# A change to a kernel

A Trainium2 kernel in Tile. Each change is traced through the code before it is run; then its result is given, and at the end why.

## The inputs

From the reference program:

~~~python
D_MODEL = 1024
BATCH = 1
SEQ = 512
DEPTH = 2
GRID_W = 64
CTX_LEN = 256
N_BRANCH = 4
BRANCH_W = D_MODEL // 2
HEAD_DIM = 64
A_HEADS = BRANCH_W // HEAD_DIM
A_KV = 2
W_HEADS = BRANCH_W // HEAD_DIM
W_KV = 2
WINDOW = 128
Q_BLOCK = 128
B_GROUPS = 4
B_GROUP_W = BRANCH_W // B_GROUPS
CHUNK = 128
M_HEADS = 4
M_HD = BRANCH_W // M_HEADS
M_CHUNK = 128
CONV_W = 3
ROPE_THETA = 10000.0
EPS = 1e-6
IN_LAYOUT = (
    ('a_q', A_HEADS * HEAD_DIM), ('a_k', A_KV * HEAD_DIM), ('a_v', A_KV * HEAD_DIM), ('a_gate', BRANCH_W),
    ('w_q', W_HEADS * HEAD_DIM), ('w_k', W_KV * HEAD_DIM), ('w_v', W_KV * HEAD_DIM), ('w_gate', BRANCH_W),
    ('g_u', BRANCH_W), ('g_v', BRANCH_W), ('g_gate', BRANCH_W),
    ('m_qkv', 3 * BRANCH_W), ('m_i', 2 * M_HEADS), ('m_f', 2 * M_HEADS), ('m_o', BRANCH_W), ('m_gate', BRANCH_W),
    ('merge', N_BRANCH * D_MODEL),
)
D_IN = sum(size for _, size in IN_LAYOUT)
kernel_name = 'hybrid_prefix_dit_block'
def setup_inputs(seed: int = 0) -> dict:
    key = jax.random.key(seed)
    ks = jax.random.split(key, 24)
    f32 = jnp.float32
    def nrm(k, shape, s):
        return jax.random.normal(k, shape, f32) * s
    return {
        'x': nrm(ks[0], (BATCH, SEQ, D_MODEL), 1.0),
        'c': nrm(ks[1], (BATCH, D_MODEL), 1.0),
        'ctx': nrm(ks[2], (BATCH, CTX_LEN, D_MODEL), 1.0),
        'c_ctx': nrm(ks[3], (D_MODEL,), 1.0),
        'w_mod': nrm(ks[4], (DEPTH, D_MODEL, 3 * D_MODEL), 0.2 * D_MODEL ** -0.5),
        'b_mod': nrm(ks[5], (DEPTH, 3 * D_MODEL), 0.02),
        'g_pre': 1.0 + nrm(ks[6], (DEPTH, D_MODEL), 0.02),
        'g_post': 1.0 + nrm(ks[7], (DEPTH, D_MODEL), 0.02),
        'w_in': nrm(ks[8], (DEPTH, D_MODEL, D_IN), D_MODEL ** -0.5),
        'a_q_norm': 1.0 + nrm(ks[9], (DEPTH, HEAD_DIM), 0.02),
        'a_k_norm': 1.0 + nrm(ks[10], (DEPTH, HEAD_DIM), 0.02),
        'w_sink': nrm(ks[11], (DEPTH, W_HEADS), 0.5),
        'sg_ln_g': 1.0 + nrm(ks[12], (DEPTH, BRANCH_W), 0.02),
        'sg_ln_b': nrm(ks[13], (DEPTH, BRANCH_W), 0.02),
        'sg_w': nrm(ks[14], (DEPTH, B_GROUPS, CHUNK, CHUNK), CHUNK ** -0.5),
        'sg_b': 1.0 + nrm(ks[15], (DEPTH, B_GROUPS, CHUNK), 0.1),
        'm_conv': nrm(ks[16], (DEPTH, CONV_W, 3 * BRANCH_W), CONV_W ** -0.5),
        'm_b_i': nrm(ks[17], (DEPTH, 2, M_HEADS), 0.1),
        'm_b_f': jnp.linspace(3.0, 6.0, M_HEADS, dtype=f32) + nrm(ks[18], (DEPTH, 2, M_HEADS), 0.1),
        'm_norm': 1.0 + nrm(ks[19], (DEPTH, BRANCH_W), 0.02),
        'w_branch': nrm(ks[20], (DEPTH, N_BRANCH, BRANCH_W, D_MODEL), BRANCH_W ** -0.5),
        'w_out': nrm(ks[21], (DEPTH, D_MODEL, D_MODEL), D_MODEL ** -0.5),
    }
def setup_inputs(seed=0):
    import zlib
    import numpy as np
    out = dict(_drawn_inputs(seed))
    spreads = {}
    factors = {'ctx': 4.364,
     'c_ctx': 4.592,
     'g_pre': 8.0,
     'g_post': 8.0,
     'a_q_norm': 8.0,
     'a_k_norm': 8.0,
     'w_sink': 8.0,
     'sg_ln_g': 8.0,
     'sg_ln_b': 8.0,
     'sg_b': 5.68,
     'm_b_i': 8.0,
     'm_norm': 8.0}
    for name, (base, spread) in spreads.items():
        noise = np.random.default_rng([zlib.crc32(name.encode()), seed]).standard_normal(out[name].shape)
        drawn = base * np.exp(spread * noise) if base else spread * noise
        out[name] = jnp.asarray(drawn.astype(out[name].dtype))
    for name, factor in factors.items():
        out[name] = (out[name] * factor).astype(out[name].dtype)
    return out
~~~

## The kernel

This version passes the check below. Parts that the changes do not touch are left out, as marked.

~~~python
from contextlib import ExitStack
import numpy as np
import concourse.bass as bass
import concourse.tile as tile
from concourse import mybir
from concourse._compat import with_exitstack
F32 = mybir.dt.float32
F32R = mybir.dt.float32r
AF = mybir.ActivationFunctionType
ALU = mybir.AluOpType
AX = mybir.AxisListType
PSUM = bass.MemoryType.PSUM
DRAM = bass.MemoryType.DRAM
D = 1024
KT = 8
XT = 4
NT = 6
NTOK = 768
SEQ = 512
EPS = 1e-6
NEG = -1.0e30
UW = 2176
# ... lines 23 to 45 left out
IN_UNITS = _in_units()
UNIT_POS = {n: i for i, n in enumerate([n for n in IN_UNITS if n != "a_kv"])}
MERGE0 = 6672
OFF = 250
RATIO = ((1.5, 1.3, 1.5), (1.2, 0.4, 1.5))
N2, N3 = 1, 1
LEAD = (2,4)
LAG = 26.0
SIDE_UNITS = ([(0, i) for i in range(8, 12)] + [(1, i) for i in range(8)], [(1, i) for i in range(8, 12)])
SIDE_FROM = (30, 10)
SIDE_RATE = (0.8, 0.6)
SIDE_K = 1
AFTER = {(0, 6): "g_v0", (0, 7): "g_v1", (2, 0): "g_u0", (2, 3): "g_u1"}
FILL_ORDER = (
# ... lines 60 to 63 left out
SPOTS = [{} if "g_v0" in f.split() else AFTER for f in FILL_ORDER]
GROUPS = (((4, 5, 0, 1), (2, 3)), ((0, 1), (2, 3)))
EARLY = [(l, int(n[1]), int(n[3])) for l in range(2) for n in FILL_ORDER[l].split() if n[0] == "t"]
WHOLE = [(l, b, j) for l in range(2) for b in range(4) for j in range(KT) if (l, b, j // 2) not in EARLY]
@with_exitstack
def tile_hybrid_block(ctx, tc, A, out):
    nc = tc.nc
    sy, act, dve, pool, pe = nc.sync, nc.scalar, nc.vector, nc.gpsimd, nc.tensor
    const = ctx.enter_context(tc.tile_pool(name="const", bufs=1))
    xtp = ctx.enter_context(tc.tile_pool(name="xt", bufs=1))
    wp = ctx.enter_context(tc.tile_pool(name="w", bufs=2))
    bigp = ctx.enter_context(tc.tile_pool(name="big", bufs=4))
    mp = ctx.enter_context(tc.tile_pool(name="m", bufs=8))
    vp = ctx.enter_context(tc.tile_pool(name="v", bufs=2))
    tp = ctx.enter_context(tc.tile_pool(name="t", bufs=2))
    yp = ctx.enter_context(tc.tile_pool(name="y", bufs=8))
    ps_s = ctx.enter_context(tc.tile_pool(name="ps_s", bufs=2, space=PSUM))
    ps_b = ctx.enter_context(tc.tile_pool(name="ps_b", bufs=1, space=PSUM))
    ps_d = ctx.enter_context(tc.tile_pool(name="ps_d", bufs=3, space=PSUM))
    dp = ctx.enter_context(tc.tile_pool(name="dram", bufs=1, space=DRAM))
    def S():
        return ps_s.tile([128, 1024], F32, tag="s", name="s")
    def B():
        return ps_b.tile([128, 512], F32, tag="b", name="b")
    def DB():
        return ps_d.tile([128, 512], F32, tag="d", name="d")
    def BIG(shape, dt=F32):
        return bigp.tile(shape, dt, tag="big", name="big")
    def M(n=768, dt=F32):
        return mp.tile([128, n], dt, tag="m", name="m")
    def V6(shape, dt=F32):
        return vp.tile(shape, dt, tag="v", name="v")
    def T1():
        return tp.tile([128, 256], F32, tag="t1", name="t1", bufs=7)
    def ST():
        return tp.tile([128, 512], F32, tag="st", name="st", bufs=3)
    def XS(p=128, n=256):
        return tp.tile([p, n], F32, tag="xs", name="xs", bufs=4)
    def YD(n):
        return yp.tile([128, n], F32, tag="yd", name="yd")
    def YX(n):
        return yp.tile([128, n], F32, tag="yx", name="yx", bufs=12)
    def G48(n=48):
        return yp.tile([128, n], F32, tag="g", name="g", bufs=3)
    def v3(ap, k):
        return ap.rearrange("p (k n) -> p k n", k=k)
    def bc(ap, shape):
        return ap.to_broadcast(shape)
    def rd(ap):
        return ap.bitcast(F32)
    def ctile(name, shape):
        return const.tile(shape, F32, tag=name, name=name)
    cT = const.tile([128, KT, 2], F32, tag="cT", name="cT")
    act.dma_start(out=cT, in_=A["c_both"])
    cth = const.tile([128, KT, 2], F32, tag="cth", name="cth")
# ... lines 119 to 121 left out
    dve.tensor_scalar(cH, cT, 0.5, None, op0=ALU.mult)
    id_raw = ST()[:, :128]
    act.dma_start(out=id_raw, in_=A["c_ident"])
    ident_r = const.tile([128, 128], F32R, tag="ident", name="ident")
# ... lines 126 to 131 left out
    for i in range(2):
        dve.reduce_sum(out=sel[:, i:i + 1], in_=ident[:, i:128:32], axis=AX.X)
    mask, tri = ctile("mask", [128, 2, 128]), ctile("tri", [128, 2, 128])
    cosT, sinT = ctile("cosT", [128, XT, 64]), ctile("sinT", [128, XT, 64])
    ones = const.tile([128, 128], F32, tag="ones", name="ones")
    dve.memset(ones, 1.0)
    mhalf = const.tile([128, 8], F32, tag="mhalf", name="mhalf")
    dve.memset(mhalf, -0.5)
    FIRST = ["a_kv", "a_q0"]
    FILL = [f.split() for f in FILL_ORDER]
    BRANCHES = (0, 1, 3, 2)
    stream = []
    for l in range(2):
        stream += [("in", l, n) for n in FIRST + FILL[l][:1]] + [None] * (len(FILL[l]) - 1)
        for bi, b in enumerate(BRANCHES):
            for j in range(KT):
                if (l, b, j // 2) not in EARLY:
                    stream.append(("br", l, b, j))
                elif j % 2 == 0:
                    stream.append(("bp", l, b, j // 2))
                if (bi, j) in SPOTS[l]:
                    stream.append(("in", l, SPOTS[l][bi, j]))
        stream += [("out", l, i) for _ in GROUPS[l] for i in range(4)]
    def src_of(d):
        if d[0] == "in":
            if d[2] == "a_kv":
                return A["w_akv"][d[1]], 2176
            if d[2][0] == "t":
                return A["w_mg"][EARLY.index((d[1], int(d[2][1]), int(d[2][3])))], 2048
            return A["w_in"][d[1], UNIT_POS[d[2]]], 2048
        if d[0] == "br":
            return A["w_br"][WHOLE.index(d[1:])], 1536
        if d[0] == "bp":
            return A["w_bp"][EARLY.index(d[1:])], 1024
        return A["w_out"][d[1], d[2]], 2048
    ready = {}
    state = {"next": 0}
    def start_load(i):
        src, n = src_of(stream[i])
        hn = n // 2
        def half(j):
            raw = wp.tile([128, UW // 2], F32, tag="wr", name="wr", bufs=3)
            sy.dma_start(out=raw[:, :hn], in_=src[:, j * hn:(j + 1) * hn])
            return raw[:, :hn]
        raws = [half(j) for j in range(2)] if i < 2 else [None, None]
        def split(halves=(0, 1)):
            if 0 in halves:
                ready[i] = tuple(wp.tile([128, UW], F32R, tag=t, name=t) for t in ("wh", "wl"))
            wh, wl = ready[i]
            for j in halves:
                raw = raws[j] if i < 2 else half(j)
                sl = slice(j * hn, (j + 1) * hn)
                act.copy(wh[:, sl], raw)
                dve.tensor_sub(wl[:, sl], raw, rd(wh[:, sl]))
        return split
    def emit_load(i):
        start_load(i)()
    def take(d, ahead=1):
        i = state["next"]
        assert stream[i] == d, (stream[i], d)
        state["next"] = i + 1
        for j in range(i, i + 1 + ahead):
            if j < len(stream) and j not in ready and stream[j] is not None:
                emit_load(j)
        return ready[i]
    def mm(o, l, r, start, stop):
        pe.matmul(o, l, r, start=start, stop=stop)
    modc, sums = {}, {}
    gates = [dp.tile([2, D], F32, name=f"gates{l}") for l in range(2)]
    gate_g, gate_c = {}, {}
    def side(units):
        def load(l, i, half):
            raw = wp.tile([128, UW // 2], F32, tag="wr", name="wr", bufs=3)[:, :1024]
            sy.dma_start(out=raw, in_=A["w_mod"][l, i][:, half * 1024:half * 1024 + 1024])
            return v3(raw, 4)
        sums = None
        for l, i in units:
            ns = 2 if l == 0 or i < 8 else 1
            for half in range(2):
                raw = load(l, i, half)
                yield
                if half == 0:
                    if sums is not None:
                        side_sums(*sums)
                    acc = [T1() for _ in range(ns)]
                    sums = (l, i, acc)
                for k in range(4):
                    kk = 4 * half + k
                    for s in range(ns):
                        if kk == 0:
                            dve.tensor_scalar(acc[s], raw[:, k, :], cH[:, kk, s:s + 1], None, op0=ALU.mult)
                        else:
                            dve.scalar_tensor_tensor(out=acc[s], in0=raw[:, k, :], scalar=cH[:, kk, s:s + 1],
                                                     in1=acc[s], op0=ALU.mult, op1=ALU.add)
                    if k % SIDE_K == SIDE_K - 1 and k < 3:
                        yield
        yield
        side_sums(*sums)
    def side_sums(l, i, acc):
        ns = len(acc)
        pc = DB()
        for s in range(ns):
            for h in range(2):
                mm(pc[:, 2 * s + h:2 * s + h + 1], acc[s][:, h * 128:h * 128 + 128], ones[:, 0:1], True, True)
        if (l, i) in ((1, 0), (0, 8), (1, 8)):
            n = 16 if i == 0 else 8
            raw = const.tile([128, 2, n], F32, tag=f"sums{n}", name="sums", bufs=1)
            bcol = const.tile([128, n], F32, tag=f"bcol{n}", name="bcol", bufs=1)
            gcol = const.tile([128, 8], F32, tag="gcol", name="gcol", bufs=2)
            sy.dma_start(out=bcol, in_=A["b_col"][l][:, 0:16] if n == 16 else A["b_col"][l][:, 16:24])
            sy.dma_start(out=gcol, in_=A["g_pre"][l] if n == 16 else A["g_pcol"][l])
            sums[l, i // 8] = (raw, bcol, gcol)
        raw, bcol, gcol = sums[l, i // 8]
        c = 2 * i if i < 8 else 2 * i - 16
        act.copy(raw[:, :ns, c:c + 2], pc[:, :2 * ns].rearrange("p (s h) -> p s h", s=ns))
        if i == 7:
            dve.tensor_add(raw, raw, bc(bcol.rearrange("p (o n) -> p o n", o=1), [128, 2, 16]))
            mc = modc[l] = const.tile([128, KT, 4], F32, tag="modc", name="modc", bufs=2)
            rv = raw.rearrange("p s (j h) -> p j s h", h=2)
            dve.tensor_copy(mc[:, :, 2:4], rv[:, :, :, 0])
            dve.scalar_tensor_tensor(out=mc[:, :, 0:2], in0=rv[:, :, :, 1], scalar=1.0,
                                     in1=bc(gcol.rearrange("p (n o) -> p n o", o=1), [128, 8, 2]),
                                     op0=ALU.add, op1=ALU.mult)
        elif i == 11:
            raw = raw[:, :ns, :]
            for op, t in ((ALU.add, bcol), (ALU.mult, gcol)):
                dve.tensor_tensor(out=raw, in0=raw, in1=bc(t.rearrange("p (o n) -> p o n", o=1), [128, ns, 8]), op=op)
            pt = DB()
            pe.transpose(pt[:8 * ns, :128], raw.rearrange("p s n -> p (s n)"), ident)
            rows = T1()[:8 * ns, :128]
            act.copy(rows, pt[:8 * ns, :128])
            sy.dma_start(out=gates[l][:ns].rearrange("s (n c) -> (s n) c", n=8), in_=rows)
    def load_gates(l, i):
        if i % 2 == 0:
            g = gate_g[l, i // 2] = M(512)
            sy.dma_start(out=g, in_=bc(gates[l][0:1, i * 256:i * 256 + 512], [128, 512]))
        if l == 0:
            gate_c[i] = XS()
            sy.dma_start(out=gate_c[i], in_=bc(gates[l][1:2, i * 256:i * 256 + 256], [128, 256]))
    def rstd(r, ss, n, cnt, eps, post=1.0):
        dve.tensor_scalar(r, ss, 1.0 / cnt, eps, op0=ALU.mult, op1=ALU.add)
        pool.tensor_tensor(out=r, in0=r, in1=mhalf[:, :n], op=ALU.pow)
        if post != 1.0:
            dve.tensor_scalar(r, r, post, None, op0=ALU.mult)
        return r
    xT = {}
    def new_xT():
        xT["h"] = xtp.tile([128, KT, NTOK], F32R, tag="xh", name="xh")
        xT["l"] = xtp.tile([128, KT, NTOK], F32R, tag="xl", name="xl")
    spare = {}
    def load_mod(i):
        src = A["w_mod"][0, i]
        parts = {2: ((wp, "wh", UW, 8),), 3: ((wp, "wl", UW, 8),), 4: ((vp, "v", 1536, 6), (mp, "m", 768, 2)),
                 5: ((vp, "v", 1536, 6), (mp, "m", 768, 2)),
                 6: ((mp, "m", 768, 3), (mp, "m", 768, 3), (mp, "m", 768, 2))}.get(i, ((bigp, "big", 3072, 8),))
        w = []
        for p, tag, size, n in parts:
            raw = spare.pop(i, None)
            if raw is None:
                raw = p.tile([128, size], F32, tag=tag, name=tag)
            k = len(w)
            sy.dma_start(out=raw[:, :n * 256], in_=src[:, k * 256:(k + n) * 256])
            w += [raw[:, q * 256:q * 256 + 256] for q in range(n)]
        return w
    held = {}
    def prologue():
        bcol = const.tile([128, 16], F32, tag="bcol16", name="bcol", bufs=1)
        gp = const.tile([128, KT], F32, tag="gpre", name="gpre")
        b1 = const.tile([128, KT], F32, tag="b1", name="b1")
        mc = modc[0] = const.tile([128, KT, 4], F32, tag="modc", name="modc", bufs=2)
        for t, src in ((bcol, A["b_col"][0][:, 0:16]), (gp, A["g_pre"][0]), (cosT, A["c_cos"]), (sinT, A["c_sin"]),
                       (mask, A["c_mask"]), (tri, A["c_tri"])):
            pool.dma_start(out=t, in_=src)
        dve.tensor_scalar(b1, bcol[:, 1:16:2], 1.0, None, op0=ALU.add)
        new_xT()
        xx = []
        pm, rows = [], {}
        def sums_of(j):
            ps = pm[j % len(pm)]
            for k in range(KT):
                q = 32 * (k % 4)
                mm(ps[q:q + 32, :256], cP[:, k, :], wm[j][k], k < 4, k >= 4)
        def rows_of(j):
            rows[j] = T1()
            act.copy(rows[j], pm[j % len(pm)][:, :256])
        def column(j):
            ps = pm[j % len(pm)]
            for h in range(2):
                mm(ps[:, 256 + 2 * h:258 + 2 * h], rows[j][:, h * 128:h * 128 + 128], sel, True, True)
            dve.tensor_scalar(mc[:, j, 2:4], ps[:, 256:258], bcol[:, 2 * j:2 * j + 1], None, op0=ALU.add)
            dve.tensor_scalar(mc[:, j, 0:2], ps[:, 258:260], b1[:, j:j + 1], gp[:, j:j + 1],
                              op0=ALU.add, op1=ALU.mult)
        def xa(t):
            return xx[t // 3][:, t % 3, :]
        def squares(t):
            ss = YD(2)
            for h in range(2):
                jk = ST()
                act.activation(jk, xa(t)[:, h * 512:(h + 1) * 512], AF.Square, accum_out=ss[:, h:h + 1])
            s1, r = YD(1), YD(1)
            pool.tensor_tensor(out=s1, in0=ss[:, 0:1], in1=ss[:, 1:2], op=ALU.add)
            pool.tensor_scalar(r, s1, 1.0 / 1024.0, EPS, op0=ALU.mult, op1=ALU.add)
            pool.tensor_tensor(out=r, in0=r, in1=mhalf[:, :1], op=ALU.pow)
            return r
        def turned(t, r):
            dve.tensor_scalar(xa(t), xa(t), r[:, 0:1], None, op0=ALU.mult)
            ps = S()
            for j in range(KT):
                pe.transpose(ps[:, j * 128:(j + 1) * 128], xa(t)[:, j * 128:(j + 1) * 128], ident)
            return ps
        def back(t, ps):
            act.copy(xa(t)[:, 0:384], ps[:, 0:384])
            dve.tensor_copy(xa(t)[:, 384:1024], ps[:, 384:1024])
        def channels(j):
            tmp = M(768)
            js = slice(j * 128, j * 128 + 128)
            for c, o, n, v in ((0, 0, 3, xx[0][:, :, js]), (0, 3, 1, xx[1][:, 0:1, js]), (1, 4, 2, xx[1][:, 1:3, js])):
                act.activation(tmp[:, o * 128:(o + n) * 128].rearrange("p (t q) -> p t q", t=n), v, AF.Identity,
                               bias=mc[:, j, 2 + c:3 + c], scale=mc[:, j, c:c + 1])
            dve.tensor_copy(xT["h"][:, j, :], tmp)
            dve.tensor_sub(xT["l"][:, j, :], tmp, rd(xT["h"][:, j, :]))
        def warm(n):
            for _ in range(n):
                mm(pm[0][:, 256:512], ident, cP.rearrange("p k n -> p (k n)"), True, True)
        with tc.manual_schedule(engines={mybir.EngineType.PE, mybir.EngineType.Activation, mybir.EngineType.DVE, mybir.EngineType.SP}):
            wm = [load_mod(0)]
            for i in range(2):
                xx.append(BIG([128, 3, D]))
                for t in range(3 * i, 3 * i + 3):
                    sy.dma_start(out=xa(t), in_=A["x"][t] if t < XT else A["ctx"][t - XT])
            split0 = start_load(0)
            wm += [load_mod(i) for i in range(1, 4)]
            wm += [load_mod(i) for i in range(4, 7)]
            pm += [B()]
            sums_of(0)
            wm.append(load_mod(7))
            split1 = start_load(1)
            done = []
            r = squares(0)
            warm(1)
            for t in range(NT):
                warm(2)
                done.append(turned(t, r))
                if t + 1 < NT:
                    r = squares(t + 1)
                if t == 0:
                    rows_of(0)
                if t > 0:
                    back(t - 1, done[t - 1])
            column(0)
            split0((0,))
            back(NT - 1, done[NT - 1])
            wh, wl = take(("in", 0, "a_kv"), 0)
            w = held["w"] = v3(wh[:, :8 * 272], 8), v3(wl[:, :8 * 272], 8)
            s2, s3 = S(), S()
            acc = [DB(), DB(), DB(), s2[:, 0:512], s2[:, 512:1024]]
            pm += [s3[:, 0:512], s3[:, 512:1024]]
            sums_of(1)
            channels(0)
            rows_of(1)
            column(1)
            split0((1,))
            for j in range(KT):
                for i, (ps, t) in enumerate(zip(acc, TILES)):
                    if i == 2:
                        if j + 2 < KT:
                            sums_of(j + 2)
                        if j + 1 < KT:
                            channels(j + 1)
                        if j + 2 < KT:
                            rows_of(j + 2)
                        if j in (5, 6):
                            split1((j - 5,))
                    if i == 4 and j + 2 < KT:
                        column(j + 2)
                    tok_step(ps, w, 272, t, j)
        for ps, t in zip(acc, TILES):
            held[t] = ps
    TOK_US = 2.65
    def in_unit(l, name):
        n = 272 if name == "a_kv" else 256
        wh, wl = take(("in", l, name), 0 if name == "a_q0" else 1)
        return v3(wh[:, :8 * n], 8), v3(wl[:, :8 * n], 8)
    def tok_mm(w, n, t):
        ps = DB()
        for k in range(KT):
            tok_step(ps, w, n, t, k)
        return ps
    def tok_step(ps, w, n, t, k):
        wh, wl = w
        ts = slice(t * 128, t * 128 + 128)
        h, lo = xT["h"][:, k, ts], xT["l"][:, k, ts]
        mm(ps[:, :n], h, wh[:, k, :n], k == 0, False)
        mm(ps[:, :n], h, wl[:, k, :n], False, False)
        mm(ps[:, :n], lo, wh[:, k, :n], False, k == KT - 1)
    SEGX, SEGC = slice(0, SEQ), slice(SEQ, NTOK)
    def seg_mm(wh, wl, mh, ml, nk, seg):
        ps = DB()
        n = seg.stop - seg.start
        for k in range(nk):
            mm(ps[:, :n], wh(k), mh(k)[:, seg], k == 0, False)
            mm(ps[:, :n], wh(k), ml(k)[:, seg], False, False)
            mm(ps[:, :n], wl(k), mh(k)[:, seg], False, k == nk - 1)
        return ps[:, :n]
    def xh_k(k):
        return xT["h"][:, k, :]
    def xl_k(k):
        return xT["l"][:, k, :]
    def x_seg(w, c, seg):
        wh, wl = w
        cs = slice(c * 128, c * 128 + 128)
        return seg_mm(lambda k: wh[:, k, cs], lambda k: wl[:, k, cs], xh_k, xl_k, KT, seg)
    def seg_us(seg, passes=24):
        return passes * 0.217 * (seg.stop - seg.start) / 512.0
    def rope_tables(g):
        tab = M(512).rearrange("p (s t d) -> p s t d", s=2, t=XT)
        gv = bc(g.rearrange("p (o d) -> p o d", o=1), [128, XT, 64])
        dve.tensor_mul(tab[:, 0], cosT, gv)
        dve.tensor_mul(tab[:, 1], sinT, gv)
        return tab[:, 0], tab[:, 1]
    def evacuate(ps, nh, g):
        n = nh * 64
        e, a = T1()[:, :n], T1()[:, :n]
        act.copy(e, ps[:, :n])
        r = None
        if g is not None:
            act.activation(a, ps[:, :n], AF.Square)
            ss = YD(4)[:, :nh]
            dve.tensor_reduce(out=ss, in_=a.rearrange("p (h d) -> p h d", h=nh), op=ALU.add, axis=AX.X)
            r = rstd(YD(4)[:, :nh], ss, nh, 64.0, EPS)
        return e, a, r
    def rotate(ear, nh, t, g, tabs, copies):
        e, a, r = ear
        shape = [128, nh, 64]
        ev, av = (z.rearrange("p (h d) -> p h d", h=nh) for z in (e, a))
        if r is not None:
            dve.tensor_mul(ev, ev, bc(r.rearrange("p (h o) -> p h o", o=1), shape))
        if t < XT:
            dve.tensor_mul(av, ev, bc(tabs[0][:, t:t + 1, :], shape))
            dve.tensor_mul(ev, ev, bc(tabs[1][:, t:t + 1, :], shape))
            dve.tensor_add(av[:, :, 0:32], av[:, :, 0:32], ev[:, :, 32:64])
            dve.tensor_add(av[:, :, 32:64], av[:, :, 32:64], ev[:, :, 0:32])
            ev, e = av, a
        elif g is not None:
            dve.tensor_mul(ev, ev, bc(g.rearrange("p (o d) -> p o d", o=1), shape))
        st = ST()
        sv = st.rearrange("p (h s d) -> p h s d", h=nh, s=2 * copies)
        f = e.rearrange("p (h o d) -> p h o d", h=nh, o=1).to_broadcast([128, nh, copies, 64])
        act.copy(sv[:, :, 0:copies, :].bitcast(F32R), f)
        dve.tensor_sub(sv[:, :, copies:, :].bitcast(F32R), f, sv[:, :, 0:copies, :])
        return st
    def turn(st, dst, mark, done):
        pt = DB().bitcast(F32R)
        for h in range(4):
            pe.transpose(pt[:, h * 128:(h + 1) * 128], st[:, h * 128:(h + 1) * 128].bitcast(F32R), ident_r)
        act.copy(dst, v3(pt, 4))
        if mark is not None:
            done.add(mark)
    stage2, stage3 = [], []
    def drain(n2, n3):
        while len(stage3) > n3:
            turn(*stage3.pop(0))
        while len(stage2) > n2:
            f, rest = stage2.pop(0)
            stage3.append((f(),) + rest)
    def idle_drain():
        drain(max(0, len(stage2) - 1), max(0, len(stage3) - 1))
    TILES = (4, 5, 0, 1, 2, 3)
    def q_unit(l, name, g, dst, nq, mark, done):
        w = in_unit(l, name)
        qT = BIG([128, 4, NTOK], F32R)
        dst.append(qT)
        tabs = rope_tables(g) if g is not None else (cosT, sinT)
        tiles = [t for t in TILES if t < nq]
        for t in tiles:
            ps = tok_mm(w, 256, t)
            drain(N2, N3)
            ear = evacuate(ps, 4, g)
            stage2.append((lambda ear=ear, t=t: rotate(ear, 4, t, g, tabs, 1),
                           (qT[:, :, t * 128:(t + 1) * 128], mark if t == tiles[-1] else None, done)))
            yield TOK_US + 0.44
    def kv_unit(l, name, g, kT, Vt, after=None):
        w = held.pop("w", None) or in_unit(l, name)
        tabs = rope_tables(g) if g is not None else (cosT, sinT)
        for t in TILES:
            ps = held.pop(t) if t in held else tok_mm(w, 272 if name == "a_kv" else 256, t)
            drain(N2, N3)
            pv = ps[:, 128:256].rearrange("p (h d) -> p h d", h=2)
            act.copy(Vt[:, t, :, 0:64], pv)
            dve.tensor_sub(Vt[:, t, :, 64:128], pv, rd(Vt[:, t, :, 0:64]))
            if after is not None:
                after(t, ps)
            ear = evacuate(ps, 2, g)
            stage2.append((lambda ear=ear, t=t: rotate(ear, 2, t, g, tabs, 2),
                           (kT[:, :, t * 128:(t + 1) * 128], None, None)))
            yield TOK_US + 0.44
    def gate_unit(l, b, i, sgd, segs):
        w = in_unit(l, f"gate{b}_{i}")
        for c in range(2):
            for seg in segs:
                ps = x_seg(w, c, seg)
                idle_drain()
                n = seg.stop - seg.start
                th = ST()
                act.activation(th[:, :n], ps, AF.Tanh, scale=0.5)
                dve.scalar_tensor_tensor(out=th[:, :n], in0=th[:, :n], scalar=1.0, in1=ps,
                                         op0=ALU.add, op1=ALU.mult)
                sy.dma_start(out=sgd[b, 2 * i + c][:, seg], in_=th[:, :n])
                yield seg_us(seg)
    def early_unit(l, name, thd, segs):
        b, i = int(name[1]), int(name[3])
        wh, wl = take(("in", l, name))
        for c in range(2):
            mh, ml = (v3(w[:, c * 1024:c * 1024 + 1024], 8) for w in (wh, wl))
            for seg in segs:
                ps = seg_mm(lambda k: mh[:, k, :], lambda k: ml[:, k, :], xh_k, xl_k, KT, seg)
                idle_drain()
                n = seg.stop - seg.start
                th = ST()
                act.activation(th[:, :n], ps, AF.Tanh, scale=0.5)
                sy.dma_start(out=thd[b, 2 * i + c][:, seg], in_=th[:, :n])
                yield seg_us(seg)
    def mo_unit(l, i, omd, nq):
        w = in_unit(l, f"m_o{i}")
        g = T1()
        sy.dma_start(out=g, in_=bc(A["m_norm"][l, :, i * 256:i * 256 + 256], [128, 256]))
        for t in range(nq):
            ps = tok_mm(w, 256, t)
            idle_drain()
            th = T1()
            act.activation(th, ps[:, :256], AF.Tanh, scale=0.5)
            dve.scalar_tensor_tensor(out=th, in0=th, scalar=1.0, in1=g, op0=ALU.add, op1=ALU.mult)
            sy.dma_start(out=omd[2 * i:2 * i + 2, :, t * 128:(t + 1) * 128].rearrange("h p d -> p h d"), in_=v3(th, 2))
            yield TOK_US
    def m_unit(l, i, zd, res):
        taps = res["taps"]
        w = in_unit(l, f"m{i}")
        for c in range(2):
# ... lines 570 to 572 left out
            for seg in segs:
                ps = x_seg(w, c, seg)
                idle_drain()
                n = seg.stop - seg.start
                zz = ST()[:, :n]
                act.activation(zz, ps, AF.Copy, scale=taps[:, j, 1:2])
                dve.scalar_tensor_tensor(out=zz[:, 1:], in0=ps[:, :n - 1], scalar=taps[:, j, 0:1],
# ... lines 580 to 586 left out
            if r == 2:
                res["done"].add(("M", h))
    def gelu2(dst, ps, acc=None):
        e, sq = T1(), T1()
        act.copy(e, ps)
        act.activation(sq, ps, AF.Square, scale=float(np.sqrt(0.044715)))
        dve.scalar_tensor_tensor(out=sq, in0=sq, scalar=1.0, in1=e, op0=ALU.add, op1=ALU.mult)
        act.activation(sq, sq, AF.Tanh, scale=float(np.sqrt(2.0 / np.pi)))
        dve.scalar_tensor_tensor(out=dst, in0=sq, scalar=1.0, in1=e, op0=ALU.add, op1=ALU.mult, accum_out=acc)
    def spatial(l, ydram, nq, tails, res):
        if res is not None:
# ... lines 598 to 600 left out
            grab(res, "v6")
            rows = V6([128, 2, 768])
            ra, rb = rows[:, 0, :], rows[:, 1, :]
        else:
# ... lines 605 to 611 left out
        sgb = const.tile([128, 4], F32, tag="sgb", name="sgb")
        sy.dma_start(out=sgb, in_=A["sg_b"][l])
        V = BIG([128, NT, 512])
        vsum = const.tile([128, NT, 2], F32, tag="vsum", name="vsum")
# ... lines 616 to 627 left out
        for i in range(2):
            w = in_unit(l, f"g_u{i}")
            for t in range(nq):
# ... lines 631 to 639 left out
                dst = ydram[2, 2 * i:2 * i + 2, :, t * 128:(t + 1) * 128]
                tails.append(lambda v=v, dst=dst: turn_out(v, dst))
                yield TOK_US + 0.22
            if i == 1 and res is not None:
# ... lines 644 to 648 left out
    def turn_out(v, dst):
        pt = DB()
        for g in range(2):
            pe.transpose(pt[:, g * 128:(g + 1) * 128], v[:, g * 128:(g + 1) * 128], ident)
        ys = T1()
        act.mul(ys, pt[:, :256], 0.5)
        sy.dma_start(out=dst.rearrange("g p t -> p g t"), in_=v3(ys, 2))
    def spatial_norm(v, vs, lng, lnb):
        nmu = YD(1)
        dve.tensor_add(nmu, vs[:, 0:1], vs[:, 1:2])
        dve.tensor_scalar(nmu, nmu, -1.0 / 512.0, None, op0=ALU.mult)
        ss = YD(1)
        jk = ST()
        act.activation(jk, v, AF.Square, bias=nmu[:, 0:1], accum_out=ss)
        r = rstd(YD(1), ss, 1, 512.0, 4.0 * EPS)
        dve.scalar_tensor_tensor(out=v, in0=v, scalar=nmu[:, 0:1], in1=lng, op0=ALU.add, op1=ALU.mult)
        dve.scalar_tensor_tensor(out=v, in0=v, scalar=r[:, 0:1], in1=lnb, op0=ALU.mult, op1=ALU.add)
    def spatial_mix(v, sgw, sgb):
        ps = DB()
        for g in range(4):
            gs = slice(g * 128, (g + 1) * 128)
            mm(ps[:, gs], sgw[g], v[:, gs], True, True)
        for g in range(4):
            gs = slice(g * 128, (g + 1) * 128)
            act.activation(v[:, gs], ps[:, gs], AF.Identity, bias=sgb[:, g:g + 1])
    def attend_scores(qT, kv, kT, hl, pair, mode, sc, sink, sums):
        is_x = pair[0] < XT
        Ps = []
        for t in pair:
# ... lines 678 to 687 left out
            else:
# ... lines 689 to 693 left out
                if len(loc) == 3:
                    pieces.append((512, loc[2] * 128, 128))
                n = 256 + 128 * len(loc)
            for (pc, kc, cn) in pieces:
# ... lines 698 to 713 left out
            P = M(n)
            act.activation(P, ps[:, :n], AF.Exp, bias=nm[:, 0:1], scale=sc, accum_out=sm)
            if sink is not None:
                es = YX(1)
                act.activation(es, sink[1], AF.Exp, bias=nm[:, 0:1])
                dve.tensor_add(sm, sm, es)
            Ps.append((P, cols))
            yield 0.0011 * n
        return Ps
    def attend_values(Ps, Vt, kv, pair, mode, yT, hl):
# ... lines 724 to 734 left out
        pv = B()
        done = 0
        total = sum(len(g) for g in groups)
        for g in groups:
# ... lines 739 to 750 left out
            for (j, q0, nq) in g:
                oc = slice(q0 * 128, (q0 + nq) * 128)
                ic = slice(o, o + nq * 128)
                vs = Vt[:, j, kv, :]
                mm(pv[:, oc], vs, ph[:, ic], done == 0, False)
                done += 1
                mm(pv[:, oc], vs, pl[:, ic], False, done == total)
                o += nq * 128
            yield 0.0017 * n
# ... lines 760 to 764 left out
    def attention(l, mode, b, ydram, rsd, res):
# ... lines 766 to 769 left out
        if mode == "W":
            sk = const.tile([128, 16], F32, tag="sink", name="sink")
# ... lines 772 to 798 left out
    def finish_attend(pend, ydram, b, mode):
        Ps, Vt, kv, pair, yT, hl, hp = pend
        yield from attend_values(Ps, Vt, kv, pair, mode, yT, hl)
        if hl % 2 == 1:
            sy.dma_start(out=ydram[b, 2 * kv + hp][:, pair[0] * 128:pair[0] * 128 + 256], in_=yT)
    KAPPA = 0.25 * 128.0 ** -0.5
    ORDER = ([4, 5, 0, 1, 2, 3], [5, 4, 3, 2, 1, 0])
    def gate_setup(l):
        G = const.tile([128, 2, 2, NT, 4], F32, tag="gates", name="gates")
        bia = const.tile([128, 16], F32, tag="gbias", name="gbias")
        sy.dma_start(out=bia, in_=bc(A["m_b"][l], [128, 16]))
        def after(t, ps):
            dve.tensor_add(G[:, :, :, t, :].rearrange("p a d h -> p (a d) h"),
                           ps[:, 256:272].rearrange("p (a h) -> p a h", a=4),
                           bia.rearrange("p (a h) -> p a h", a=4))
        return G, after
    def gate_math(l, G):
# ... lines 816 to 828 left out
        bs = const.tile([128, 48], F32, tag="gb", name="gb")
        bl = const.tile([128, 48], F32, tag="gbl", name="gbl")
# ... lines 831 to 833 left out
        u = const.tile([128, 2, 32], F32, tag="gu", name="gu")
# ... lines 835 to 839 left out
        ca = const.tile([64, 128], F32, tag="gca", name="gca")
        cb = const.tile([64, 128], F32, tag="gcb", name="gcb")
# ... lines 842 to 860 left out
        uc = const.tile([128, 128], F32, tag="guc", name="guc")
# ... lines 862 to 864 left out
        MP = const.tile([128, 2, 32], F32, tag="gmp", name="gmp")
        ML = const.tile([128, 2, 24], F32, tag="gml", name="gml")
# ... lines 867 to 882 left out
        fl2 = const.tile([128, 48], F32, tag="gfl", name="gfl")
        act.activation(fl2, Mt, AF.Exp, scale=-1.0)
        dve.tensor_scalar(fl2, fl2, 2.0, None, op0=ALU.mult)
        wk = const.tile([128, 48], F32, tag="gwk", name="gwk")
# ... lines 887 to 890 left out
        aa = const.tile([128, 48], F32, tag="gaa", name="gaa")
# ... lines 892 to 899 left out
        nmd = dp.tile([2, 4, NT * 128], F32, name=f"nmd{l}")
# ... lines 901 to 904 left out
    def mlstm_prep(h, gm, zd, nq, res):
# ... lines 906 to 937 left out
        W, Q, KW = [], [], []
        n = nq * 128
        for d in range(2):
# ... lines 941 to 952 left out
            dve.tensor_mul(v3(kw, NT), v3(kt, NT),
                           bc(wkc.rearrange("p (c o) -> p c o", o=1), [128, NT, 128]))
            W.append(nm)
            Q.append(qs)
            KW.append(kw)
            yield 1.0
        return va, W, Q, KW, qT
    def mlstm_scan(l, h, gm, pre, omd, nq, ydram):
# ... lines 961 to 963 left out
        C = [None, None]
        for s in range(NT):
# ... lines 966 to 1003 left out
            C = Cn
        ss, r = YX(8), YX(8)
        for c in range(nq):
            jk = XS(128, 128)
            act.activation(jk, H[:, c * 128:(c + 1) * 128], AF.Square, accum_out=ss[:, c:c + 1])
        rstd(r[:, :nq], ss[:, :nq], nq, 128.0, EPS, 0.5)
        for c in range(nq):
            cs = slice(c * 128, (c + 1) * 128)
# ... lines 1012 to 1021 left out
    def dense(l, ydram, sgd, thd, zd, omd, res, units):
        nq = NT if l == 0 else XT
        segs = [SEGX, SEGC] if l == 0 else [SEGX]
        for name in units:
            if name in ("a_kv", "w_kv"):
# ... lines 1027 to 1030 left out
                kT = BIG([128, 4, NTOK], F32R)
                Vt = V6([128, NT, 2, 128], F32R)
                res[name[0].upper()] = (kT, Vt, [])
                if name == "a_kv":
                    gq = const.tile([128, 64], F32, tag="gq", name="gq")
                    gk = const.tile([128, 64], F32, tag="gk", name="gk")
# ... lines 1037 to 1044 left out
            elif name[1:3] == "_q":
# ... lines 1046 to 1048 left out
                yield from q_unit(l, name, res["gq"] if m == "A" else None, res[m][2], nq,
                                  (m, int(name[3])), res["done"])
            elif name[:2] == "g_":
                if name == "g_v0":
# ... lines 1053 to 1061 left out
            elif name.startswith("m_o"):
                yield from mo_unit(l, int(name[3]), omd, nq)
                res["done"].add(("O", int(name[3])))
            elif name[0] == "m":
                i = int(name[1])
                if i == 0:
                    taps = const.tile([128, 12, 3], F32, tag="taps", name="taps")
# ... lines 1069 to 1071 left out
    CHAINS = (("w_kv", "w_q0", "w_q1"), ("m_o0", "m_o1"), ("g_v0", "g_v1", "g_u0", "g_u1"), ("m0", "m1", "m2", "m3", "m4", "m5"))
    def needs(name):
        return int(name[:2] == "w_" or name == "g_v0"), int(name in ("w_kv", "g_v0"))
    def pick(left, cur, res):
        since = res["clock"] - LAG
        held = [res[w] + sum(n for at, x, n in res["late"] if x == w and at > since) + c
                for w, c in zip(("big", "v6"), needs(cur))]
        able = [n for n in left if not any(n in c and any(m in left for m in c[:c.index(n)]) for c in CHAINS)]
        for n in able:
            if all(not b or h + b <= ROOM[w] for b, h, w in zip(needs(n), held, ("big", "v6"))):
                return n
        return able[0]
# ... lines 1084 to 1105 left out
    def mixers(l, ydram, rsd, zd, omd, res):
# ... lines 1107 to 1110 left out
        yield from attention(l, "W", 1, ydram, rsd, res)
        res["done"].add("W end")
        res["phase"] = 2
        pre = None
# ... lines 1115 to 1144 left out
    ROOM = {"big": 4, "v6": 2}
    def fits(res, c):
        if c[0] == "need":
            return c[1] in res["done"]
        return res[c[1]] + c[2] <= ROOM[c[1]]
    def release(res, what, n):
        res[what] -= n
        res["late"].append((res["clock"], what, n))
    def grab(res, what):
        res[what] += 1
        assert res[what] <= ROOM[what]
    def interleave(X, Dn, res, ratio):
        credit = 0.0
        held = None
# ... lines 1159 to 1196 left out
    def merge(l, ydram, rsd, sgd, thd):
# ... lines 1198 to 1203 left out
        zs = {}
        done = False
        for bi, b in enumerate(BRANCHES):
            gh, gl = BIG([128, 4, NTOK], F32R), BIG([128, 4, NTOK], F32R)
# ... lines 1208 to 1220 left out
            for j in range(KT):
                if bi == 0 and j in (0, 2, 4):
                    zt = V6([128, 2, NTOK]) if j < 4 else BIG([128, 4, NTOK])
                    zb += [zt[:, i, :] for i in range(2 if j < 4 else 4)]
                z = zb[j]
# ... lines 1226 to 1257 left out
                if bi == 3 and j < 6:
# ... lines 1259 to 1261 left out
                    elif j in (2, 4):
                        pt = V6([128, 2, NTOK], F32R)
                        parts = [pt[:, i, :] for i in range(2)]
                    elif j > 1:
# ... lines 1266 to 1269 left out
                if (bi, j) in SPOTS[l]:
                    while next(gating) is not None:
                        pass
                    done = SPOTS[l][bi, j] == "g_u1"
                elif done and tails:
                    tails.pop(0)()
        pt = BIG([128, 4, NTOK], F32R)
# ... lines 1277 to 1280 left out
    def split_z(z, parts, n):
        h, lo = parts.pop(0), parts.pop(0)
        act.copy(h[:, :n], z[:, :n])
        dve.tensor_sub(lo[:, :n], z[:, :n], rd(h[:, :n]))
        return h, lo
    def finish(l, zs, xdram):
        OB = (DB, DB, DB, B)
        sst = const.tile([128, NT, 4], F32, tag="sst", name="sst")
# ... lines 1289 to 1294 left out
        for grp in GROUPS[l]:
            for u in range(4):
# ... lines 1297 to 1299 left out
                for t in grp:
# ... lines 1301 to 1310 left out
                    if place[t][0] == len(obs):
                        obs.append(BIG([128, 3, D]))
                    o = obs[place[t][0]][:, place[t][1], :]
                    g = gate_c[u] if t >= XT else gate_g[l, u // 2][:, (u % 2) * 256:(u % 2) * 256 + 256]
                    dve.tensor_mul(o[:, us], ps[:, :256], g)
                    jk = T1()
                    act.activation(jk, ps[:, :256], AF.Square, accum_out=sst[:, t, u:u + 1])
                    if u == 3:
                        xn = finish_tile(l, t, o, sst, xdram)
                        if l == 0:
                            late.append(lambda t=t, xn=xn: next_x(t, xn))
        return late
    def finish_tile(l, t, o, sst, xdram):
        s1 = YD(1)
        dve.reduce_sum(out=s1, in_=sst[:, t, :], axis=AX.X)
        r = rstd(YD(1), s1, 1, 1024.0, 16.0 * EPS)
        if l == 0:
            src = A["x"][t] if t < XT else A["ctx"][t - XT]
# ... lines 1329 to 1331 left out
        for h in range(2):
            hs = slice(h * 512, h * 512 + 512)
            x = ST()
            sy.dma_start(out=x, in_=src[:, hs])
            dve.scalar_tensor_tensor(out=o[:, hs], in0=o[:, hs], scalar=r[:, 0:1], in1=x, op0=ALU.mult, op1=ALU.add)
# ... lines 1337 to 1340 left out
        if t < XT:
            sy.dma_start(out=xdram[t], in_=o)
        ss = YD(1)
        act.activation(S(), o, AF.Square, accum_out=ss)
        r = rstd(YD(1), ss, 1, 1024.0, EPS)
        if si:
            dve.tensor_scalar(o, o, r[:, 0:1], None, op0=ALU.mult)
# ... lines 1348 to 1368 left out
    xdram = dp.tile([XT, 128, D], F32, name="x1")
    prologue()
    for l in range(2):
        ydram = dp.tile([4, 4, 128, NTOK], F32, name=f"yd{l}")
        sgd = dp.tile([4, 4, 128, NTOK], F32, name=f"sg{l}")
        omd = dp.tile([4, 128, NTOK], F32, name=f"om{l}")
        zd = dp.tile([12, 128, NTOK], F32, name=f"z{l}")
        rsd = dp.tile([2, 8, NTOK if l == 0 else SEQ], F32, name=f"rs{l}")
        thd = dp.tile([4, KT, 128, NTOK], F32, name=f"th{l}")
        res = {"done": set(), "big": 0, "v6": 0, "clock": 0.0, "late": [], "phase": 0}
        ga, gb = (dense(l, ydram, sgd, thd, zd, omd, res, [n]) for n in FIRST)
        steps = FIRST0 if l == 0 else FIRST1
# ... lines 1381 to 1393 left out
_OUTS = [((4, 128, 1024), "float32")]
# ... lines 1395 to 1402 left out
    def tiles(w, k):
        return c(w.reshape(k, 128, w.shape[-1]).transpose(1, 0, 2)).reshape(128, -1)
# ... lines 1405 to 1460 left out
def kernel(**inputs):
# ... lines 1462 to 1465 left out
    for name, a in _layout(inputs).items():
        a = np.ascontiguousarray(a)
        arrays[f"in_{name}_dram"] = a
        aps[name] = nc.dram_tensor(f"in_{name}_dram", a.shape, mybir.dt.from_np(a.dtype), kind="ExternalInput").ap()
    shape, dtype = _OUTS[0]
    out = nc.dram_tensor("out_0_dram", shape, mybir.dt.from_np(np.dtype(dtype)), kind="ExternalOutput").ap()
# ... lines 1472 to 1476 left out
~~~

## The check

Each version is built for the chip and then run in the instruction-level simulator with its race detector on. The run must end, and the outputs must be finite and agree with the reference within bounds. A version can fail by a data race, a semaphore race, a deadlock, NaN or inf, wrong values, a read of memory that it has not written, or a refusal by the build. The simulator fills memory that was never written with NaN and refuses most reads of bytes that still belong to an earlier tile. Tile gives a tile its slot at its first write; tiles of one tag take their slots in the order in which the code first writes them, while other ready work may be reordered; a deadlock over slots is found when the kernel is built.

## Change 1, to the kernel above

~~~diff
--- before.py
+++ after.py
@@ -324,13 +324,9 @@
         def xa(t):
             return xx[t // 3][:, t % 3, :]
         def squares(t):
-            ss = YD(2)
-            for h in range(2):
-                jk = ST()
-                act.activation(jk, xa(t)[:, h * 512:(h + 1) * 512], AF.Square, accum_out=ss[:, h:h + 1])
-            s1, r = YD(1), YD(1)
-            pool.tensor_tensor(out=s1, in0=ss[:, 0:1], in1=ss[:, 1:2], op=ALU.add)
-            pool.tensor_scalar(r, s1, 1.0 / 1024.0, EPS, op0=ALU.mult, op1=ALU.add)
+            ss, r = YD(1), YD(1)
+            act.activation(jk, xa(t), AF.Square, accum_out=ss)
+            pool.tensor_scalar(r, ss, 1.0 / 1024.0, EPS, op0=ALU.mult, op1=ALU.add)
             pool.tensor_tensor(out=r, in0=r, in1=mhalf[:, :1], op=ALU.pow)
             return r
         def turned(t, r):
@@ -367,6 +363,7 @@
             wm.append(load_mod(7))
             split1 = start_load(1)
             done = []
+            jk = V6([128, D])
             r = squares(0)
             warm(1)
             for t in range(NT):
~~~

### Trace

1. The diff, in order.
- Hunk one, `squares(t)`: the two half-row Squares into `ST()` (tag "st", 3 slots) become one Square of `xa(t)`, [128, 1024], into a shared `jk`, accumulating into `ss = YD(1)`. The Pool add that made `s1` goes. The "yd" tiles per call drop from 3 to 2.
- Hunk two: `jk = V6([128, D])`, pool `vp`, tag "v", `bufs=2`, is named once before `r = squares(0)`.

2. Name and shape. `squares` is a closure in `prologue`, and `jk` is a local of `prologue` assigned before the first call, so the name resolves. The output is [128, 1024] F32, the input `xx[t // 3][:, t % 3, :]` is [128, 1024], and both are in SBUF. The tag already holds 1536-column tiles, so a slot of 6144 bytes takes the 4096 bytes without growth.

3. Arithmetic. `accum_out=ss` sums all 1024 squares per partition. Pool then computes `ss / 1024 + EPS` and the power -0.5. The old sum of two halves is the same quantity up to fp32 rounding. `jk` itself is only written, so no unwritten bytes are read there.

4. Who else holds tag "v" when `jk` is first written? In `load_mod`, the dict has `4: ((vp, "v", 1536, 6), (mp, "m", 768, 2))` and the same for 5. `spare = {}` is printed with nothing added in `prologue`, so `spare.pop(i, None)` gives None and `p.tile(... tag=tag ...)` is called. That tile has the pool's `bufs=2`, as `V6` has.

5. Order of first writes on tag "v". `wm += [load_mod(i) for i in range(4, 7)]` stands before `jk = V6([128, D])`. The first writes are the `sy.dma_start` for unit 4 (slot 0), then for unit 5 (slot 1), then the Square of `squares(0)` into `jk`. `jk` is the third tile on two slots, so it must wait for the release of unit 4's or unit 5's tile.

6. When is unit 4's tile released? Its reader is `sums_of(4)`, through `wm[j][k]` with k = 0..5 in the "v" part. The printed call is `sums_of(j + 2)` in the last loop, at j = 2. Unit 5 is read by `sums_of(5)` at j = 3. No earlier reader finishes either: before the loop only `sums_of(0)` and `sums_of(1)` run.

7. Could PE reach `sums_of(4)` ahead of the Square? The block is under `tc.manual_schedule` with PE, Activation, DVE and SP listed, so their order is the written one. PE order: `sums_of(0)`, `warm(1)`, `warm(2)`, the eight transposes of `turned(0, r)`, and so on to tile 5, `sums_of(1)`, `sums_of(2)`, `sums_of(3)`, `sums_of(4)`.

8. What do the transposes of tile 0 need? `dve.tensor_scalar(xa(t), xa(t), r[:, 0:1], ...)` writes `xa(0)` before `pe.transpose` reads it. It needs `r`, which Pool forms from `ss`, which the Square of `squares(0)` writes. The cycle is: Square(0) waits for a "v" slot; the slot waits for `sums_of(4)`; that stands behind the transposes of tile 0 on PE; those wait for `r`; `r` waits for Square(0).

9. Does data alone also hold it, apart from PE's queue? `sums_of(4)` writes `pm[4 % 3] = pm[1]`, in `s3`, allocated from the two-slot "s" tag after all six `turned` calls. Those "s" tiles need the normalised `xa`. So even a free reordering leaves `s3` behind tile 0's output.

10. Does the old code have this wait? `jk = ST()` used tag "st", which `load_mod` never takes. The earlier `id_raw = ST()` has its readers before the prologue as far as printed. The change alone moves the scratch onto the occupied tag.

11. Other places. Reuse of one `jk` across six Squares is on ScalarE alone; Tile tracks the write-after-write. "yd" has 8 slots and fewer tiles than before. Tag "m" is untouched. The loads for units 6 and 7 add nothing on "v".

12. Weighing: the cycle in step 8 exists on every schedule permitted, because both slots are filled by tiles whose only reads lie after the Square's own consumers. It is met when the slots are allotted at build, before any value is computed. The forecast is a deadlock over the "v" slots, reported by the build.

Verdict before the run: it deadlocks (chance of passing: 3 in 100).

### Result

The version deadlocked.

~~~text
DeadlockException: Deadlock detected!
Tile gu_15991 (needed by I-15992, InstMemset from kernel.py::832) is waiting for a slot of tag 'gu' (without tag= or offset=, a tile's tag is its name) of pool 'const' (bufs=1); all of that tag's slots are held by gu_4278.
Tile gmp_16036 (needed by I-16038, InstMemset from kernel.py::864) is waiting for a slot of tag 'gmp' (without tag= or offset=, a tile's tag is its name) of pool 'const' (bufs=1); all of that tag's slots are held by gmp_4353.
Tile v_181 (needed by I-184, InstActivation from kernel.py::328) is waiting for a slot of tag 'v' (without tag= or offset=, a tile's tag is its name) of pool 'v' (bufs=2); all of that tag's slots are held by v_152, v_156.
Tile wr_179 (needed by I-180, InstDMACopy from kernel.py::174) is waiting for a slot of tag 'wr' (without tag= or offset=, a tile's tag is its name) of pool 'w' (bufs=3); all of that tag's slots are held by wr_142, wr_144, wr_177.
Tile bcol_7008 (needed by I-7010, InstDMACopy from kernel.py::241) is waiting for a slot of tag 'bcol16' of pool 'const' (bufs=1); all of that tag's slots are held by bcol_117.
Tile gq_13484 (needed by I-13486, InstDMACopy from kernel.py::1034) is waiting for a slot of tag 'gq' (without tag= or offset=, a tile's tag is its name) of pool 'const' (bufs=1); all of that tag's slots are held by gq_595.
Tile gk_13485 (needed by I-13487, InstDMACopy from kernel.py::1035) is waiting for a slot of tag 'gk' (without tag= or offset=, a tile's tag is its name) of pool 'const' (bufs=1); all of that tag's slots are held by gk_596.
Tile gbias_13489 (needed by I-13490, InstDMACopy from kernel.py::806) is waiting for a slot of tag 'gbias' (without tag= or offset=, a tile's tag is its name) of pool 'const' (bufs=1); all of that tag's slots are held by gbias_600.
[cut]
~~~

## Trying a fix

Steps 5 to 8 found it: v_181, wanted by I-184 at kernel.py::328, is `jk`; v_152 and v_156 are units 4 and 5. The scratch needs 1024 columns elsewhere; tag "wh" has a slot free until `split0((0,))`, after the sixth Square.

~~~diff
--- before.py
+++ after.py
@@ -364,5 +364,5 @@
             split1 = start_load(1)
             done = []
-            jk = V6([128, D])
+            jk = wp.tile([128, D], F32, tag="wh", name="wh")
             r = squares(0)
             warm(1)
~~~

Tag "wh" has two slots: unit 2's load takes one and `jk` the other. `split0((0,))` then waits only for `squares(5)`, earlier in ScalarE's order; `split1((0,))` at j = 5 follows `sums_of(2)`. The 1024 columns fit in 2176, so no space is added. The risk is another slot wait that the first message's cut part concealed; one accumulator over 1024 squares should only change rounding. Chance of passing: 91 in 100.

The patched version passed the check.

The run confirms that the cycle over tag "v" is gone and that no other fault stops this version; the patched version was not run on a chip. The patch cures the fault and keeps the whole-row Square. It gives up the spare "wh" slot during the six Squares, but `split0((0,))` already stands behind them on ScalarE. By the same count tag "wl" should serve as well, since there `load_mod(3)` takes one of two slots; that was not run.

## Why change 1 failed

The deciding rule is the check's own: a tile gets its slot at its first write, and tiles of one tag are first written in code order, so a tile beyond `bufs` waits for the last use of an earlier tile. Before the change the scratch came from `ST()`, tag "st" with 3 slots, which `load_mod` never takes; each of its tiles was freed once its own Square was done.

On a chip. The build stops while the instructions are being ordered, so no program exists and nothing reaches a chip.

The trace in hindsight. The forecast was right. Step 5 decided it, by counting three "v" tiles on two slots in order of first write; steps 6 to 8 closed the loop. Step 10 rests partly on left-out lines for the readers of `id_raw`, but the verdict does not need them. The result settles that the build itself finds the cycle. Not traced was the SP queue: the second half of `start_load(1)` was also stuck, as a consequence. The patched version passed with the scratch moved off "v" and the loads left in place.

To carry over. When a scratch tile moves to another pool tag, list the tiles of that tag first written before it and find each one's last use, read or write; if in every slot that use must come after something that waits for the scratch, through data, another slot or a fixed engine order, the build deadlocks.
